# A change to a kernel

A Trainium2 kernel in raw Bass. Each change is traced through the code before it is run; then its result is given, and at the end why.

## The inputs

From the reference program:

~~~python
D_MODEL = 1024
BATCH = 1
SEQ = 512
DEPTH = 2
A_HEADS = 4
A_DK = 64
A_DV = 64
B_HEADS = 8
B_GROUPS = 2
B_HPG = B_HEADS // B_GROUPS
B_DH = 64
C_HEADS = 4
C_DH = 64
MIX_WIDTH = A_HEADS * A_DV + B_HEADS * B_DH + C_HEADS * C_DH
D_FF = 4 * D_MODEL
ROPE_THETA = 500000.0
ROT_DIM = B_DH // 4
EPS = 1e-6
NEG_BIG = -1e30
POS_BIG = 1e30
TINY = 1e-30
HGRN_CHUNK = 64
CMP_BLOCK = 32
CMP_STRIDE = 16
CMP_HIDDEN = 128
SEL_BLOCK = 64
SEL_TOPK = 16
WINDOW = 512
NSA_QBLOCK = 64
FOX_QBLOCK = 128
IN_SPLIT = (
    A_HEADS * A_DK, A_HEADS * A_DK, A_HEADS * A_DV, A_HEADS * A_DV,
    B_HEADS * B_DH,
    B_GROUPS * B_DH, B_GROUPS * B_DH,
    B_GROUPS * B_DH, B_GROUPS * B_DH,
    B_GROUPS * B_DH, B_GROUPS * B_DH,
    3 * B_HEADS,
    C_HEADS * C_DH, C_HEADS * C_DH, C_HEADS * C_DH, C_HEADS,
)
IN_WIDTH = sum(IN_SPLIT)
GRID_W = 64
Q_BLOCK = 128
A_HEAD_DIM = 64
A_ROT = A_HEAD_DIM // 4
A_Q = A_HEADS * 2 * A_HEAD_DIM
A_K = A_HEADS * 2 * A_HEAD_DIM
B_NOPE = 64
def setup_inputs(seed=0):
    out = dict(first_inputs(seed))
    for name, value in second_inputs(seed + 1).items():
        if name != "x":
            out[name + "_2"] = value
    return out
def setup_inputs(seed=0):
    import zlib
    import numpy as np
    out = dict(_drawn_inputs(seed))
    spreads = {}
    factors = {'hgrn_lb_logits': 2.873,
     'hgrn_onorm_g': 4.092,
     'nsa_qn_g': 8.0,
     'nsa_kn_g': 8.0,
     'nsa_cmp_pos': 5.445,
     'fox_qn_g': 5.579,
     'fox_kn_g': 6.067,
     'fox_fb': 27.41,
     'even_lam_q1_2': 7.242,
     'even_lam_k1_2': 8.0,
     'even_lam_q2_2': 8.0,
     'even_lam_k2_2': 6.391,
     'even_subln_g_2': 33.202,
     'even_q_norm_g_2': 8.0,
     'even_w_uq_2': 2.927,
     'even_kv_norm_g_2': 8.0,
     'odd_rel_bias_2': 43.86,
     'b_router_group_2': 6.918,
     'b_router_expert_2': 20.98}
    for name, (base, spread) in spreads.items():
        noise = np.random.default_rng([zlib.crc32(name.encode()), seed]).standard_normal(out[name].shape)
        drawn = base * np.exp(spread * noise) if base else spread * noise
        out[name] = jnp.asarray(drawn.astype(out[name].dtype))
    for name, factor in factors.items():
        out[name] = (out[name] * factor).astype(out[name].dtype)
    return out
~~~

## The kernel

This version passes the check below. Parts that the changes do not touch are left out, as marked.

~~~python
import math
from contextlib import ExitStack
import concourse.bass as bass
from concourse import mybir
F32 = mybir.dt.float32
F32R = mybir.dt.float32r
U32 = mybir.dt.uint32
ALU = mybir.AluOpType
ACT = mybir.ActivationFunctionType
AX = mybir.AxisListType
ADD, SUB, MUL, MAX, MIN = ALU.add, ALU.subtract, ALU.mult, ALU.max, ALU.min
NEG = -1e30
TINY = 1e-30
BOUND = 1e38
S, D = 512, 1024
# ... lines 16 to 78 left out
        self.h, self.step, self.n, self.at = handle, step, 0, {}
    def __call__(self, *key):
        self.n += self.step
        self.at[key] = self.n
# ... lines 83 to 101 left out
        self.S, self.real, self.e, self.seen = S, real, Null(), {}
# ... lines 103 to 105 left out
    def wait_ge(self, name, *key):
        sig = self.S[name]
        if self.counting:
            return
        value = sig.at[key]
        if self.seen.get(name, 0) < value:
            self.seen[name] = value
            self.real.wait_ge(sig.h, value)
    def wait_any(self, names, *key):
        if self.counting:
            return
        have = [n for n in names if key in self.S[n].at]
        assert have, (names, key)
        for n in have:
            self.wait_ge(n, *key)
    def then(self, name, inst, *key):
        key = key or ("step", self.S[name].n)
        inst.then_inc(*self.S[name](*key))
        self.wait_ge(name, *key)
# ... lines 125 to 131 left out
def bc(ap, axis, n):
# ... lines 133 to 135 left out
    return a.broadcast_to(sh)
# ... lines 137 to 146 left out
class Kern:
# ... lines 148 to 151 left out
        at = (nc.sbuf_base + 31) // 32 * 32
        ctx.enter_context(nc.sbuf_tensor("arena", [128, self.total], F32))
        self.mem = nc.alloc_sbuf_tensor_at("mem", [128, self.total], F32, offset=at)
        self.at, self.rounded = at, {}
# ... lines 156 to 159 left out
        self.S = Sigs(nc, ctx)
# ... lines 161 to 164 left out
    def m(self, off, n, parts=128, p0=0):
        assert off + n <= self.total, (off, n)
        return self.mem[p0:p0 + parts, off:off + n]
    def r(self, off, n):
        assert off + n <= self.total and n <= 4096, (off, n)
        if (off, n) not in self.rounded:
            self.rounded[off, n] = self.nc.alloc_sbuf_tensor_at(f"r{off}_{n}", [128, n], F32R,
# ... lines 172 to 183 left out
    def layout(self):
# ... lines 185 to 187 left out
        self.slots = [self.alloc(4096) for _ in range(3)]
# ... lines 189 to 238 left out
        self.chunks, self.where, self.before, self.freed = weight_chunks(self.A), {}, {}, {}
        held, order, at, even = {}, list(self.slots), 0, 0
# ... lines 241 to 346 left out
        self.K, self.S, self.name, self.prev = K, K.S, name, prev.name if prev else None
# ... lines 348 to 363 left out
        K = self.K
# ... lines 365 to 373 left out
        K, S = self.K, self.S
# ... lines 375 to 393 left out
    S, v = K.S, dve.e
# ... lines 395 to 408 left out
    def __init__(self, K, name, prev, lo, src=None, hi=None, first=4, ready=None):
# ... lines 410 to 412 left out
        K = self.K
# ... lines 414 to 451 left out
        self.k, self.at, self.stride = k, at, stride or n
        self.mode, self.n, self.chunk, self.hi, self.lo = mode, n, chunk, hi, lo
        self.group, self.first, self.last, self.acts, self.dves, self.gain = group, first, last, acts, dves, gain
class Dense(Stage):
    DEPTH = 4
    BANKS = ("dn_ev_a", "dn_ev_v")
    def __init__(self, K, name, prev, jobs, turn=None):
# ... lines 459 to 462 left out
        K = self.K
# ... lines 464 to 470 left out
        K = self.K
        job, kk = self.plan[i]
        o = K.spare + 1024 * ((self.p0 + i) % 4)
        n, at = job.n, job.at + kk * job.stride
# ... lines 475 to 494 left out
    def product(self, pe, i, j):
        job, kk = self.plan[i]
        _, wh, wl = self.piece(i)
# ... lines 498 to 544 left out
    def high(self, act, i):
        job, kk = self.plan[i]
        w, wh, _ = self.piece(i)
# ... lines 548 to 596 left out
        K = self.K
# ... lines 598 to 606 left out
def adds(K, n, alpha=None, factor=None):
# ... lines 608 to 620 left out
    S, e = K.S, (act or dve).e
# ... lines 622 to 687 left out
def ropes(dve, name, x, half, cs, scratch, *key):
    e, (p, t, n, _) = dve.e, x.shape
# ... lines 690 to 703 left out
class Mixer(Dense):
# ... lines 705 to 726 left out
        K, F = self.K, self.F
# ... lines 728 to 740 left out
        K, S, l = self.K, self.S, self.F.l
# ... lines 742 to 756 left out
        S = self.S
# ... lines 758 to 841 left out
        K, S, sid = self.K, self.S, self.name
# ... lines 843 to 853 left out
        K, S, sid, v = self.K, self.S, self.name, dve.e
# ... lines 855 to 865 left out
        K, S, sid = self.K, self.S, self.name
# ... lines 867 to 872 left out
        F, S = self.F, self.S
# ... lines 874 to 879 left out
        F, S, v = self.F, self.S, dve.e
# ... lines 881 to 887 left out
        F, K, v = self.F, self.K, dve.e
# ... lines 889 to 902 left out
        F, K, S, sid = self.F, self.K, self.S, self.name
# ... lines 904 to 929 left out
        F, K, S, sid, v = self.F, self.K, self.S, self.name, dve.e
# ... lines 931 to 945 left out
        F, K, S, sid = self.F, self.K, self.S, self.name
# ... lines 947 to 953 left out
        F, K, S, sid = self.F, self.K, self.S, self.name
# ... lines 955 to 968 left out
        F, S, sid, v = self.F, self.S, self.name, dve.e
# ... lines 970 to 983 left out
    def pool(self, pool):
        F, S, sid, v = self.F, self.S, self.name, pool.e
# ... lines 986 to 990 left out
        for lev in range(1, 9):
# ... lines 992 to 998 left out
            right = P2[:, :, 1, L - 1:L].broadcast_to([128, nb, L])
            left = P2[:, :, 0, L - 1:L].broadcast_to([128, nb, L])
            pool.then("hg_up", v.tensor_tensor(S2[:, :, 0, :], S2[:, :, 0, :], right, MUL))
            v.tensor_tensor(P2[:, :, 1, :], P2[:, :, 1, :], left, MUL).then_inc(*S["hg_ps"](sid, lev + 1))
    def finish_act(self, act):
# ... lines 1004 to 1006 left out
        for _ in head_norm(self.K, act, None, "ho", (self.name,), *self.result()):
            yield
    def result(self):
        K, F = self.K, self.F
        return (F.O.rearrange("p (n d) -> p n d", n=16), 16, 64, K.g[F.l]["hgrn_onorm_g"],
                self.osq.rearrange("p (n d) -> p n d", n=16), K.small[:, 32:48])
    def finish_dve(self, dve):
        K, F, S, sid, v, g = self.K, self.F, self.S, self.name, dve.e, self.G
# ... lines 1015 to 1022 left out
        for _ in norm:
# ... lines 1024 to 1034 left out
        K, F = self.K, self.F
# ... lines 1036 to 1039 left out
        S, (x, sq, ss) = self.S, self.keys()
# ... lines 1041 to 1049 left out
        K, S, l, v, (x, sq, ss) = self.K, self.S, self.F.l, dve.e, self.keys()
# ... lines 1051 to 1071 left out
    def unit(self, k, what):
        K, F = self.K, self.F
        t, c, n, gn, roped, _ = what
# ... lines 1075 to 1077 left out
    def norms(self, act, dve):
        K, units, going = self.K, self.units(), []
        eng = act or dve
        for k in range(len(units) + 1):
# ... lines 1082 to 1088 left out
            if k:
                for _ in going[k - 1]:
# ... lines 1091 to 1098 left out
        K, F, S, l = self.K, self.F, self.S, self.F.l
# ... lines 1100 to 1141 left out
        K, F, S, l = self.K, self.F, self.S, self.F.l
# ... lines 1143 to 1163 left out
        K, F, S, l, v = self.K, self.F, self.S, self.F.l, dve.e
# ... lines 1165 to 1217 left out
        S, l, v = self.S, self.F.l, dve.e
# ... lines 1219 to 1231 left out
class Causal(Stage):
    UNITS, AHEAD = 20, 5
# ... lines 1234 to 1238 left out
        self.F, self.M = F, M
        super().__init__(K, name, prev)
    def setup(self):
        K, F, W, H = self.K, self.F, self.F.W, self.K.HTo
# ... lines 1243 to 1264 left out
        self.M.osq = K.m(W, 1024)
        self.M.G = K.m(W + 1024, 1024).rearrange("p (t n) -> p t n", t=4)
        self.added = [n for n in range(self.UNITS) if not self.direct(n)]
# ... lines 1268 to 1270 left out
        for n in range(self.UNITS):
# ... lines 1272 to 1276 left out
        K.frees(("hold", F.l), "cz_b", self.name, self.UNITS - 1, 2)
    def batch(self, n):
        return (n + 2) // 4
    def closes(self, n):
        return n + 1 < self.UNITS and self.batch(n) < self.batch(n + 1)
    def ebuf(self, n):
        return n % 2 if n < 4 else 2 + n % 3
    def levels(self, n):
        return (4, 5) if n == 0 else (n + self.AHEAD,) if n + self.AHEAD < self.UNITS else ()
# ... lines 1286 to 1328 left out
    def pe_level(self, pe, n, p):
        K, S, sid = self.K, self.S, self.name
        kq, kk, q1, k1, _, _ = self.unit(n)
# ... lines 1332 to 1344 left out
    def pe_rows(self, pe, b):
        S, sid = self.S, self.name
        bank = self.claim(pe, ("m", b))
        for n in range(self.UNITS):
# ... lines 1349 to 1354 left out
    def pe_scores(self, pe, n, p):
        K, S, sid = self.K, self.S, self.name
        _, kk, q1, k1, k2, _ = self.unit(n)
        b = self.batch(n)
        pe.wait_ge("cz_row", sid, "m", b)
        pe.wait_ge("cz_dup", sid, *kk, "low", 1)
        if n:
            pe.wait_ge("cz_e", sid, n - 1, p)
        bank, row = K.bank[p], self.MR[b % 2]
        for j, c in (((0, 0),), ((1, 0), (3, 384)), ((2, 0),))[p]:
            qs, ks = slice(128 * j, 512), slice(128 * j, 128 * j + 128)
            out = bank[:, c:c + 512 - 128 * j]
            pe.e.matmul(out, k1[:, ks], q1[:, qs], start=True, stop=False)
            pe.e.matmul(out, k2[:, ks], q1[:, qs], start=False, stop=False)
            pe.e.matmul(out, self.sel[(n + 2) % 4], row[:, qs], start=False, stop=False)
            r = pe.e.matmul(bank[:, c:c + 128], self.identr, self.maskk, start=False, stop=True)
        r.then_inc(*S["cz_b"](sid, n, p))
    def pe_values(self, pe, n, t):
        S, sid = self.S, self.name
        slot, e = self.unit(n)[5], self.ebuf(n)
        if t == 0 and n >= 2:
            pe.wait_ge("cz_out", sid, n - 2)
        blocks = ((0, self.EX[e], 128 * t), (1, self.EY[e], 128 * t - 128), (2, self.EZ[e], 128 * t - 256),
                  (3, self.EY[e], 384))
        for j, src, c in blocks[0:t + 1]:
            pe.wait_ge("cz_e", sid, n, (0, 1, 2, 1)[j])
            r = pe.e.matmul(self.result(n)[:, 65 * t:65 * t + 65], src[:, c:c + 128], self.F.V[:, j, slot, :],
                            start=j == 0, stop=j == t)
        if t == 3:
            r.then_inc(*S["cz_pv"](sid, n))
# ... lines 1385 to 1387 left out
        S, sid, KC = self.S, self.name, self.F.KC
# ... lines 1389 to 1396 left out
        K, S, sid = self.K, self.S, self.name
# ... lines 1398 to 1405 left out
        S, sid = self.S, self.name
# ... lines 1407 to 1420 left out
        K, F, S, sid = self.K, self.F, self.S, self.name
# ... lines 1422 to 1428 left out
    def pe(self, pe):
        K, S, sid = self.K, self.S, self.name
# ... lines 1431 to 1441 left out
        for n in range(self.UNITS + 1):
            now, old, new = n < self.UNITS, n > 0, self.levels(n) if n < self.UNITS else ()
# ... lines 1444 to 1448 left out
            if now:
                for p in range(3):
                    self.pe_scores(pe, n, p)
            if old:
                for t in range(4):
                    self.pe_values(pe, n - 1, t)
# ... lines 1455 to 1472 left out
        sid, q = self.name, key[0] in ("q", "fq")
# ... lines 1474 to 1484 left out
    def act_exp(self, act, n):
        S, sid, e = self.S, self.name, self.ebuf(n)
        before = [m for m in range(n) if self.ebuf(m) == e]
# ... lines 1488 to 1501 left out
        F, S, sid = self.F, self.S, self.name
# ... lines 1503 to 1511 left out
    def act(self, act):
        S, sid = self.S, self.name
# ... lines 1514 to 1519 left out
        for n in range(self.UNITS):
# ... lines 1521 to 1540 left out
        sid, (his, los), ps = self.name, self.targets(key), self.ring(key)
# ... lines 1542 to 1550 left out
        S, sid, b, i = self.S, self.name, self.batch(n), (n + 2) % 4
# ... lines 1552 to 1563 left out
        F, S, sid, v = self.F, self.S, self.name, dve.e
# ... lines 1565 to 1582 left out
        K, F, S, sid, v = self.K, self.F, self.S, self.name, dve.e
# ... lines 1584 to 1617 left out
        K, F, S, sid, v = self.K, self.F, self.S, self.name, dve.e
# ... lines 1619 to 1641 left out
    def dve(self, dve):
        K, S, sid, v = self.K, self.S, self.name, dve.e
# ... lines 1644 to 1653 left out
        for n in range(self.UNITS + 1):
# ... lines 1655 to 1660 left out
            for m in self.levels(n) if n < self.UNITS else ():
# ... lines 1662 to 1666 left out
        sid, (his, los) = self.name, self.targets(key)
# ... lines 1668 to 1673 left out
        sid = self.name
# ... lines 1675 to 1695 left out
class Ffn(Dense):
    def __init__(self, K, name, prev, l, hlo, turn):
# ... lines 1698 to 1700 left out
        late = [base + 512 * i for i in range(15)] + [hlo + 6144]
        self.ah = [K.r(o, 512) for o in early[0:8] + late[0:8]]
        self.al = [K.r(o, 512) for o in early[8:16] + late[8:16]]
# ... lines 1704 to 1723 left out
        K, v = self.K, dve.e
# ... lines 1725 to 1731 left out
        S, i = self.S, 16 * job.half + 4 * job.c + j
# ... lines 1733 to 1743 left out
        S, i, v = self.S, 16 * job.half + 4 * job.c + j, dve.e
# ... lines 1745 to 1757 left out
    def __init__(self, K, l, names, off, other=None):
        self.K, self.l, self.names = K, l, (names, l)
        self.gb, self.bb = K.m(off, 1024), K.m(off + 1024 if other is None else other, 1024)
    def load(self, sp):
        for b, n in ((self.gb, "_g_2"), (self.bb, "_b_2")):
            sp.e.dma_start(b, self.K.A[self.names[0] + n][self.l].partition_broadcast(128)).then_inc(
                *self.K.S["d_ln"](self.names))
class Out(Dense):
    def __init__(self, K, name, prev, chunk, hi, lo, alpha=None, turn=None):
        lo = lo if callable(lo) else K.block(lo)
        jobs = [Job("tok", 512, (*chunk, n), K.block(hi), lo, n, **adds(K, n, alpha)) for n in range(2)]
        super().__init__(K, name, prev, jobs, turn)
class Even:
    def __init__(self, K):
        o, H = K.L0, K.HTo
        def rows(at, n, t=4):
            return K.m(o + at, n).rearrange("p (t n) -> p t n", t=t)
        self.QK, self.V = rows(0, 4096), rows(4096, 2048)
        self.LH, self.LL = (K.r(o + at, 1536).rearrange("p (k n) -> p k n", k=3) for at in (4096, 7808))
        self.LC, self.lo = rows(6144, 1664), o + 9344
        self.MIX = rows(9344, 2048)
        self.KF = K.m(o + 13440, 3072).rearrange("p (t h d) -> p t h d", t=4, h=8)
        self.UQ = K.m(o + 16512, 3072).rearrange("p (q t n) -> p q t n", q=4, t=4)
        self.VB = rows(19584, 2048)
        self.squared = [K.m(o + 13440 + 256 * i, 256) for i in range(8)]
        c = o + 21664
        self.r2, self.sg = K.m(c, 128).rearrange("p (t n) -> p t n", t=4), K.m(c + 128, 128)
        self.lam4 = K.m(c + 256, 256).rearrange("p (w n) -> p w n", w=4)
        self.qg, self.kg, self.lam = K.m(c + 512, 2), K.m(c + 520, 1), K.m(c + 528, 8)
        self.f = K.m(c + 536, 8).rearrange("p (w t) -> p w t", w=2)
        self.SUM, self.krs = K.m(c + 544, 128), K.m(c + 672, 192)
        self.c, self.r0, self.ss, self.var = (K.m(c + 864 + 16 * i, 16) for i in range(4))
        self.scratch = K.m(o + 7808, 1536)
        self.heads = [[K.m(o + 6144 + 1024 * i + 512 * w, 512) for w in range(2)] for i in range(2)]
        self.pairs = [[[K.r(o + at + 512 * w, 512)[0:96, :] for w in range(4)] for at in ats]
# ... lines 1793 to 1799 stand in the diff
        A = K.A
        self.loads = [(self.lam4[:, i, :], A[f"even_lam_{n}_2"][0].partition_broadcast(128))
                      for i, n in enumerate(("q1", "k1", "q2", "k2"))]
        self.loads += [(self.sg, A["even_subln_g_2"][0].partition_broadcast(128)), (K.m(c, 128), A["c_rope2"]),
                       (self.qg, A["even_q_norm_g_2"]), (self.kg, A["even_kv_norm_g_2"])]
    def mixed_lo(self, k):
        return self.mixed[k][1]
class EvenProj(Dense):
    def __init__(self, K, name, prev, M):
        self.M = M
        hi, lo = K.block(K.HTo), K.block(M.lo)
        def scaled(w, *pieces):
            def acts(act, st, job, j, ps):
                if j % 2 == 0:
                    for dst, view in pieces:
                        r = act.e.activation(dst(j), view(ps), ACT.Copy, scale=M.f[:, w, j:j + 1])
                    r.then_inc(*st.S["dn_ev_a"](st.name, job.group, j))
            def dves(dve, st, job, j, ps):
                if j % 2:
                    for dst, view in pieces:
                        r = dve.e.tensor_scalar(dst(j), view(ps), M.f[:, w, j:j + 1], None, MUL)
                    r.then_inc(*st.S["dn_ev_v"](st.name, job.group, j))
            return {"acts": acts, "dves": dves}
        def part(p):
            return lambda ps: ps.rearrange("p (h d) -> p h d", h=4)[:, :, 64 * p:64 * p + 64]
        def plain(c, n, g, dst):
            return Job("tok", n, ("even", c), hi, lo, g, **copies(dst))
        jobs = [plain(3, 416, 0, lambda j: M.LC[:, j, :]), plain(0, 512, 1, lambda j: M.QK[:, j, 0:512])]
        for i in range(2):
            jobs.append(Job("tok", 384, ("mla",), lambda kk: M.LH[:, kk, :], lambda kk: M.LL[:, kk, :], 2 + i, gain=M.qg,
                            k=2, at=384 * i, stride=768, **scaled(
                                0, (lambda j, i=i: M.UQ[:, 2 * i:2 * i + 2, j, :],
                                    lambda ps: ps.rearrange("p (q n) -> p q n", q=2)))))
# ... lines 1833 to 1852 left out
        K, M, S = self.K, self.M, self.S
# ... lines 1854 to 1867 left out
    def act_beside(self, act, i):
        K, M, S = self.K, self.M, self.S
# ... lines 1870 to 1885 left out
        if i == 15:
            act.wait_ge("ev_v", "dots")
            act.e.activation(M.lam[:, 0:2], M.lam[:, 0:2], ACT.Exp).then_inc(*S["ev_a"]("lam"))
# ... lines 1889 to 1894 left out
    def dve_beside(self, dve, i):
        K, M, S, v = self.K, self.M, self.S, dve.e
        lam, lam_init = M.lam, 0.8 - 0.6 * math.exp(-0.3 * 0)
# ... lines 1898 to 1903 left out
        if i == 12:
# ... lines 1905 to 1911 left out
            v.tensor_reduce(lam[:, 0:2], pv[:, :, 0, :], AX.X, ADD).then_inc(*S["ev_v"]("dots"))
# ... lines 1913 to 1915 left out
        if i == 16:
            dve.wait_ge("ev_a", "lam")
            dve.then("ev_v", v.tensor_tensor(lam[:, 2:3], lam[:, 1:2], lam[:, 0:1], SUB))
            dve.then("ev_v", v.tensor_scalar(lam[:, 2:3], lam[:, 2:3], -lam_init, None, ADD))
# ... lines 1920 to 1925 left out
            for g in (2, 3):
                self.out(dve, g)
            for p in range(4):
                x = M.UQ[:, p].rearrange("p t (h d) -> p t h d", h=2)[:, :, :, 64:96]
                ropes(dve, "ev_v", x, 16, M.r2, M.scratch[:, 384 * p:384 * p + 384], "uq", p)
        if i == 25:
            self.out(dve, 1)
            ropes(dve, "ev_v", M.QK[:, :, 0:512].rearrange("p t (n d) -> p t n d", n=8), 8, K.rope, M.scratch, "q")
        if i == 30:
            self.out(dve, 6)
            ropes(dve, "ev_v", M.QK[:, :, 512:1024].rearrange("p t (n d) -> p t n d", n=8), 8, K.rope, M.scratch[:, 768:],
                  "k")
        if i == 33:
            dve.wait_ge("ev_k", "rope")
            dve.wait_ge("em_t", "even_mix", "k", 0)
            v.tensor_copy(M.heads[0][1], K.bank[0][:, :]).then_inc(*S["em_lo"]("even_mix", "k", 0))
    def pool(self, pool):
        M = self.M
        pool.wait_end(self.entered)
        pool.wait_ge("ev_v", "kr", "roped")
        pool.e.tensor_copy(M.KF[:, :, :, 64:96], bc(M.LC[:, :, 384:416], 2, 8)).then_inc(*self.S["ev_k"]("rope"))
class EvenMix(Stage):
    UNITS = 32
    def __init__(self, K, name, prev, M):
        self.M = M
        super().__init__(K, name, prev)
    def setup(self):
        self.due, self.claims = {}, []
        for h in (1, 2, 3):
            for i, what in enumerate("kq"):
                self.due[4 * h - 3 + i] = (what, h)
        for h in range(8):
# ... lines 1958 to 1972 stand in the diff
            return M.T[n % 4], n - 4
# ... lines 1974 to 1980 stand in the diff
        return tuple((self.K.bank[3 + m], (n - 1, m) if n > 16 else (14 + m, 0)) for m in range(2))
    def out(self, g):
        return self.K.bank[5 + g % 2]
    def sums(self, s):
        return self.M.SUM[:, s:s + 1]
    def negm(self, s):
        return self.M.SUM[:, 64 + s:65 + s]
    def pair(self, h):
        return self.M.pairs[h // 2 % 2][h % 2]
    def lately(self, eng, what, h):
        last = {"k": 2 * 4 * (h - 1) - 1, "q": 2 * 4 * (h - 1) - 1}.get(what)
        if what in ("mk", "mq"):
            last = {0: None, 1: 31, 2: 39, 3: 47}[h // 2]
        if last is not None and last > 0:
            eng.wait_ge("at_qk", self.name, last)
    def freed(self, eng, key):
        eng.wait_ge("em_hi" if key[0] == "q" else "em_lo", self.name, *key)
    def pe_turn(self, pe, key):
        K, M, S, (what, h) = self.K, self.M, self.S, key
        i = self.claims.index(key)
        if i:
            self.freed(pe, self.claims[i - 1])
        if what == "x":
            pe.wait_ge("em_v", self.name, "mixed", h)
        for t in range(4):
            if what in "kq":
                c = 128 * h + (512 if what == "k" else 0)
                src = M.QK[:, t, c:c + 128]
            elif what == "x":
                src = M.MIX[:, t, 128 * h:128 * h + 128]
            elif what == "mk":
                src = M.KF[:, t, h, :]
            else:
                src = M.UQ[:, h // 2, t, 96 * (h % 2):96 * (h % 2) + 96]
            n = 96 if what[0] == "m" else 128
            r = pe.e.transpose(K.bank[7][0:n, 128 * t:128 * t + 128], src, K.ident)
        r.then_inc(*S["em_t"](self.name, what, h))
    def pe_scores(self, pe, n):
        K, M, S, sid, (g, t) = self.K, self.M, self.S, self.name, divmod(n, 4)
        qs = slice(128 * t, 128 * t + 128)
        for m in range(2):
            if n < 16:
                pe.wait_ge("em_hi", sid, "q", g)
                pe.wait_ge("em_lo", sid, "k", g)
            else:
                for what in ("mk", "mq"):
                    pe.wait_ge("em_lo", sid, what, 2 * (g - 4) + m)
            s = 2 * n + m
            if s >= 3:
                pe.wait_ge("at_exp", sid, s - 3)
            bank = K.bank[s % 3][:, :]
            if n < 16:
                q, k = M.heads[g % 2]
                rows = slice(64 * m, 64 * m + 64)
                r = pe.e.matmul(bank, q[rows, qs], k[rows, :], start=True, stop=True)
            else:
                qh, ql, kh, kl = self.pair(2 * (g - 4) + m)
                r = mm(pe.e, bank, [(qh[:, qs], kh), (qh[:, qs], kl), (ql[:, qs], kh)])
            r.then_inc(*S["at_qk"](sid, s))
    def pe_weights(self, pe, n):
        K, S, sid = self.K, self.S, self.name
        for m, (bank, before) in zip(self.maps(n), self.turned(n)):
            if n < 16:
                pe.wait_ge("em_c", sid, n)
            else:
                pe.wait_ge("em_n", sid, n, m)
            if before[0] >= 0:
                pe.wait_any(("at_ev_a", "at_ev_v"), sid, *before)
            for i in range(4):
                c = slice(128 * i, 128 * i + 128)
                r = pe.e.transpose(bank[:, c], self.ebuf(n, m)[0][:, c], K.ident)
            r.then_inc(*S["at_turn"](sid, n, m))
    def pe_values(self, pe, n):
        K, M, S, sid, (g, t) = self.K, self.M, self.S, self.name, divmod(n, 4)
        if t == 0 and g >= 2:
            if g < 6:
                pe.wait_ge("em_hi", sid, "raw", g - 2)
            else:
                pe.wait_ge("em_lo", sid, "x", g - 2)
        for m in self.maps(n):
            pe.wait_any(("at_ev_a", "at_ev_v"), sid, n, m)
        o, c = self.out(g), slice(128 * t, 128 * t + 128)
        for j in range(4):
            ks = slice(128 * j, 128 * j + 128)
            if n < 16:
                r = pe.e.matmul(o[:, c], self.tbuf(n, 0)[0][:, ks], M.V[:, j, 128 * g:128 * g + 128], start=j == 0,
                                stop=j == 3)
            else:
                for m in range(2):
                    h = 2 * (g - 4) + m
                    r = pe.e.matmul(o[64 * m:64 * m + 64, c], M.VB[:, j, 64 * h:64 * h + 64],
                                    self.tbuf(n, m)[0][:, ks], start=j == 0, stop=j == 3, skip_group_check=True)
# ... lines 2073 to 2087 stand in the diff
            return
        self.lately(act, what, h)
        act.wait_ge("em_t", sid, what, h)
        ps, scale = K.bank[7], {"q": 0.125, "mq": 96.0 ** -0.5}.get(what, 1.0)
        if what == "q":
            dst = M.heads[h % 2][0]
        elif what == "x":
            dst = M.mixed[h][0]
        else:
            dst, ps = self.pair(h)[0 if what == "mq" else 2], ps[0:96]
        act.e.activation(dst, ps[:, :], ACT.Copy, scale=scale).then_inc(*S["em_hi"](sid, what, h))
# ... lines 2099 to 2107 stand in the diff
                if before is not None and before >= 0:
# ... lines 2109 to 2122 stand in the diff
                if g < 4:
                    act.e.activation(M.MIX[:, :, 128 * g:128 * g + 128],
                                     self.out(g)[:, :].rearrange("p (t d) -> p t d", t=4),
# ... lines 2126 to 2132 stand in the diff
                self.follow.begin_act(act, 3)
    def dve_turned(self, dve, key):
        K, M, S, sid, v, (what, h) = self.K, self.M, self.S, self.name, dve.e, key
        ps = K.bank[7]
        if what == "q":
            return
        self.lately(dve, what, h)
        if what == "k":
            dve.wait_ge("em_t", sid, what, h)
            r = v.tensor_copy(M.heads[h % 2][1], ps[:, :])
        else:
            dve.wait_ge("em_hi", sid, what, h)
            if what == "x":
                r = v.tensor_tensor(M.mixed[h][1], ps[:, :], M.mixed[h][0].bitcast(F32), SUB)
            elif what == "mk":
                _, _, hi, lo = self.pair(h)
                r = v.tensor_tensor(lo, ps[0:96, :], hi.bitcast(F32), SUB)
            else:
                hi, lo, _, _ = self.pair(h)
                r = v.scalar_tensor_tensor(lo, ps[0:96, :], 96.0 ** -0.5, hi.bitcast(F32), MUL, SUB)
        r.then_inc(*S["em_lo"](sid, what, h))
    def dve_maximum(self, dve, s):
        dve.wait_ge("at_qk", self.name, s)
        dve.e.tensor_reduce(self.negm(s), self.K.bank[s % 3][:, :], AX.X, MAX,
                            negate=True).then_inc(*self.S["at_max"](self.name, s))
    def dve_sums(self, dve, n):
        M, S, sid, v = self.M, self.S, self.name, dve.e
        dve.wait_ge("at_exp", sid, 2 * n + 1)
# ... lines 2161 to 2188 stand in the diff
                r.then_inc(*S["em_v"](sid, "mixed", h))
# ... lines 2190 to 2212 stand in the diff
                v.tensor_tensor(M.mixed[g][1], self.out(g)[:, :], M.mixed[g][0].bitcast(F32),
                                SUB).then_inc(*S["em_lo"](sid, "x", g))
            self.dve_norm(dve, n)
            if n == 33:
                self.follow.begin_dve(dve, 3)
    def pool(self, pool):
# ... lines 2219 to 2234 stand in the diff
        pool.wait_ge("em_hi", sid, "raw", h)
        pool.e.tensor_tensor(M.sq[h].rearrange("p (t d) -> p t d", t=4), x, x, MUL).then_inc(*S["em_q"](sid, h))
# ... lines 2237 to 2244 stand in the diff
        super().__init__(K, name, prev, lo, src=src, ready=ready)
    def parts(self, u):
        t = u // 2
        if self.into:
            yield (lambda hs: hs[u % 2].rearrange("p k (c r) -> p k r c", r=8)[:, :, 2 * t:2 * t + 2, :],
                   self.ps(u).rearrange("p k (r c) -> p k r c", r=2))
            return
        turned = self.ps(u).rearrange("p k (c r) -> p k r c", r=8)
        for c0, first, n in ((16 * t + 8, 0, 16),) if t < 3 else ((56, 0, 8), (0, 8, 8)):
            yield (lambda hs, c0=c0, n=n: hs[u % 2].rearrange("p k (r c) -> p k r c", r=8)[:, :, :, c0:c0 + n],
                   turned[:, :, :, first:first + n])
    def act_unit(self, act, u):
        act.wait_ge("nx_turn", self.name, u)
        for place, ps in self.parts(u):
            r = act.e.activation(place(self.hr), ps, ACT.Copy)
        r.then_inc(*self.S["nx_hi"](self.name, u))
    def dve_unit(self, dve, u):
        dve.wait_ge("nx_hi", self.name, u)
        for place, ps in self.parts(u):
            r = dve.e.tensor_tensor(place(self.lr), ps, place(self.hr).bitcast(F32), SUB)
        r.then_inc(*self.S["nx_lo"](self.name, u))
class Odd(Stage):
    UNITS = 32
    @staticmethod
    def memory(K):
        o = K.L0
        return (K.m(o, 8192).rearrange("p (t n) -> p t n", t=4),
                K.m(o + 8192, 4160).rearrange("p (t h d) -> p t h d", t=4, h=16))
    @staticmethod
    def jobs(K, lo):
        S, (QK, V) = K.S, Odd.memory(K)
        def shifted(c):
            def acts(act, st, job, j, ps):
# ... lines 2278 to 2293 left out
    def setup(self):
        K = self.K
        o, self.QK, self.V = K.L0 + 12352, *self.memory(K)
        self.tiles = []
        for at in (o, o + 3072, K.HTo):
# ... lines 2299 to 2305 left out
        self.due = {}
        for k in range(2, 16):
            self.due.setdefault(max(0, 2 * k - 5), []).append(k)
# ... lines 2309 to 2321 left out
        K, S, sid, (hp, keys) = self.K, self.S, self.name, (k // 2, k % 2 == 0)
# ... lines 2323 to 2328 left out
    def pe_scores(self, pe, n):
        K, S, sid, (h, half) = self.K, self.S, self.name, divmod(n, 2)
        q, k1, k2 = self.tiles[h // 2 % 3][h % 2]
        pe.wait_ge("cz_lo", sid, h // 2 * 2 + 1)
        pe.wait_ge("cz_dup", sid, h // 2, h % 2)
        if n >= 3:
            pe.wait_ge("at_max", sid, n - 3)
        for u in (2 * half, 2 * half + 1):
            o = K.bank[n % 3][:, 256 * (u % 2):256 * (u % 2) + 256]
            qs = q[:, 128 * u:128 * u + 128]
            for c, k0, w in ((0, 128 * u, 256),) if u < 3 else ((0, 384, 128), (128, 0, 128)):
                for i, k in enumerate((k1, k2)):
                    r = pe.e.matmul(o[:, c:c + w], qs, k[:, k0:k0 + w], start=i == 0, stop=i == 1)
        r.then_inc(*S["at_qk"](sid, n))
    def pe_weights(self, pe, n):
        K, S, sid = self.K, self.S, self.name
        pe.wait_ge("at_exp", sid, n)
        if n >= 2:
            pe.wait_any(("at_ev_a", "at_ev_v"), sid, n - 2)
        for i in range(4):
            c = slice(128 * i, 128 * i + 128)
            r = pe.e.transpose(K.bank[3 + n % 2][:, c], self.Eb[n % 3][:, c], K.ident)
        r.then_inc(*S["at_turn"](sid, n))
    def pe_values(self, pe, n):
        K, S, sid, (h, half) = self.K, self.S, self.name, divmod(n, 2)
        pe.wait_any(("at_ev_a", "at_ev_v"), sid, n)
        if n == 0:
            pe.wait_ge("od_one", sid)
        if half == 0 and h >= 2:
            pe.wait_ge("at_fin", sid, h - 2)
        for u in (2 * half, 2 * half + 1):
            for i in range(2):
                w = self.Tb[n % 3][:, 256 * (u % 2) + 128 * i:256 * (u % 2) + 128 * i + 128]
                r = pe.e.matmul(self.out(h)[:, 65 * u:65 * u + 65], w, self.V[:, (u + i) % 4, h, :], start=i == 0,
                                stop=i == 1)
        r.then_inc(*S["at_pv"](sid, n))
    def out(self, h):
        return self.K.bank[5 + h % 2]
    def pe(self, pe):
# ... lines 2368 to 2370 left out
        for n in range(self.UNITS + 4):
            for k in self.due.get(n, ()):
                self.pe_turn(pe, k)
            if n < self.UNITS:
                self.pe_scores(pe, n)
            if 0 <= n - 2 < self.UNITS:
                self.pe_weights(pe, n - 2)
            if n >= 4:
                self.pe_values(pe, n - 4)
    def act_high(self, act, k):
        S, sid, (hp, keys) = self.S, self.name, (k // 2, k % 2 == 0)
# ... lines 2382 to 2388 left out
    def act(self, act):
        S, sid = self.S, self.name
# ... lines 2391 to 2393 left out
        for ph, n in lagged(self.UNITS, 0, 2):
            if ph == 0:
                for k in self.due.get(n, ()):
# ... lines 2397 to 2411 left out
        S, sid, (hp, keys) = self.S, self.name, (k // 2, k % 2 == 0)
# ... lines 2413 to 2419 left out
    def dve(self, dve):
        K, S, sid, v = self.K, self.S, self.name, dve.e
# ... lines 2422 to 2424 left out
        for ph, n in lagged(self.UNITS, 0, 2, 5):
            h, half = divmod(n, 2)
            if ph == 0:
# ... lines 2428 to 2437 left out
                for k in self.due.get(n, ()):
# ... lines 2439 to 2452 left out
    def pool(self, pool):
        S, sid = self.S, self.name
        pool.wait_end(self.prev)
        pool.then("od_one", pool.e.memset(self.V[:, :, :, 64], 1.0), sid)
        for hp in range(8):
# ... lines 2458 to 2460 left out
            for i in range(2):
                rows, other = slice(64 * i, 64 * i + 64), slice(64 - 64 * i, 128 - 64 * i)
                _, k1, k2 = self.tiles[hp % 3][i]
                pool.then("cz_dup", pool.e.tensor_copy(k1[other, :], k2[rows, :].bitcast(F32)))
                pool.then("cz_dup", pool.e.tensor_copy(k2[other, :], k1[rows, :].bitcast(F32)), sid, hp, i)
class OutRoute(Out):
    def __init__(self, K, name, prev, l, chunk, lo, source=None):
        self.l, self.source = l, source
        self.gains = Gains(K, l, "ln1", K.o1 + 6144)
        super().__init__(K, name, prev, chunk, K.HTo, lo, alpha=ALPHA)
    def setup(self):
        super().setup()
        K, o, o1 = self.K, self.K.L0, self.K.o1
# ... lines 2474 to 2504 left out
        K, S, l, A = self.K, self.S, self.l, self.K.A
# ... lines 2506 to 2559 left out
        S = self.S
# ... lines 2561 to 2574 left out
        K, S, l = self.K, self.S, self.l
# ... lines 2576 to 2582 left out
    def act_turned(self, act, t):
        K, S, l = self.K, self.S, self.l
        if t >= 2:
            act.wait_ge("rt_p", l, "logits", t - 2)
        for half in range(2):
            act.wait_ge("rt_p", l, "turn", t, half)
            act.e.activation(self.XT[t % 2][:, 4 * half:4 * half + 4, :], self.turned(t, half),
                             ACT.Copy).then_inc(*S["rt_x"](l, t, half))
# ... lines 2591 to 2600 left out
    def act(self, act):
        S, l = self.S, self.l
        super().act(act)
        self.act_root(act, 0)
        self.act_turned(act, 0)
        for t in range(1, 4):
            self.act_root(act, t)
            self.act_turned(act, t)
# ... lines 2609 to 2616 left out
        K, S, l, v = self.K, self.S, self.l, dve.e
# ... lines 2618 to 2638 left out
        K, S, sid, v = self.K, self.S, self.name, dve.e
# ... lines 2640 to 2683 left out
        K, S, l, v = self.K, self.S, self.l, dve.e
# ... lines 2685 to 2723 left out
        K, S, l, v, oh = self.K, self.S, self.l, dve.e, self.oh
# ... lines 2725 to 2755 left out
        K, S, l, sid = self.K, self.S, self.l, self.name
# ... lines 2757 to 2771 left out
class Experts(Stage):
# ... lines 2773 to 2777 left out
    def setup(self):
        K, o1, l = self.K, self.K.o1, self.l
# ... lines 2780 to 2795 left out
        self.place = {(e, i): n for n, (_, e, i) in enumerate(self.turns)}
# ... lines 2797 to 2817 left out
        K, name = self.K, ("moe", self.l, e, i // 4)
# ... lines 2819 to 2823 left out
        S, l = self.S, self.l
# ... lines 2825 to 2831 left out
    def pe_up(self, pe, e):
        K, S, l = self.K, self.S, self.l
        for i in range(8):
# ... lines 2835 to 2841 left out
            _, wh, wl = self.piece(e, i)
# ... lines 2843 to 2847 left out
    def pe_down(self, pe, e):
        K, S, l = self.K, self.S, self.l
# ... lines 2850 to 2852 left out
        for i in range(8, 12):
            pe.wait_ge("ex_wl", l, e, i)
            _, wh, wl = self.piece(e, i)
# ... lines 2856 to 2881 left out
    def act_high(self, act, n):
        _, e, i = self.turns[n]
# ... lines 2884 to 2886 left out
        w, wh, _ = self.piece(e, i)
        act.e.activation(wh, w, ACT.Copy).then_inc(*self.S["ex_wh"](self.l, e, i))
    def act_turned(self, act, e):
        for half in range(2):
            act.wait_ge("ex_turn", self.l, e, half)
            act.e.activation(self.XH[e % 2][:, 4 * half:4 * half + 4, :], self.turned(half),
                             ACT.Copy).then_inc(*self.S["ex_xh"](self.l, e, half))
# ... lines 2894 to 2910 left out
    def act(self, act):
# ... lines 2912 to 2914 left out
        self.act_turned(act, 0)
        for n, (c, _, i) in enumerate(self.turns):
# ... lines 2917 to 2921 left out
            if i == 0 and c:
                self.act_turned(act, c)
# ... lines 2924 to 2930 left out
    def dve_low(self, dve, n):
        _, e, i = self.turns[n]
# ... lines 2933 to 2950 left out
    def dve(self, dve):
# ... lines 2952 to 2955 left out
        for n, (c, _, i) in enumerate(self.turns):
# ... lines 2957 to 3248 left out
~~~

## The check

Each version is built for the chip and then run in the instruction-level simulator with its race detector on. The run must end, and the outputs must be finite and agree with the reference within bounds. A version can fail by a data race, a semaphore race, a deadlock, NaN or inf, wrong values, a read of memory that it has not written, or a refusal by the build. The simulator fills memory that was never written with NaN and refuses most reads of bytes that still belong to an earlier tile.

## Change 1, to the kernel above

~~~diff
--- before.py
+++ after.py
@@ -1793,7 +1793,8 @@
                       for ats in ((0, 2048), (11392, 6144))]
         self.E = [K.m(at, 512) for at in [K.spare + 512 * i for i in range(4)] + [o + 8192, o + 8704]]
         self.T = [K.m(K.spare + 2048 + 512 * i, 512) for i in range(4)]
-        self.late = [K.m(o + 512 * i, 512) for i in range(8)]
+        self.late_t = [K.m(o + 512 * i, 512) for i in range(4)]
+        self.late_e = [K.m(o + at + 512 * i, 512) for at, n in ((13440, 6), (2048, 2)) for i in range(n)]
         self.sq = [K.m(H + 512 * i, 512) for i in range(4)]
         self.mixed = [(K.block(H)(k), K.r(o + (22760 + 512 * k if k < 4 else 13440 + 768 * k), 512))
                       for k in range(8)]
@@ -1958,15 +1959,17 @@
             for i, what in enumerate(("mk", "mq")):
                 self.due[11 + 2 * h + i] = (what, h)
         for h in range(4):
-            self.due[27 + h] = ("x", h)
+            self.due[28 + h] = ("x", h)
         self.claims = [self.due[n] for n in sorted(self.due)]
+    def on_dve(self, n):
+        return n % 2 == 0
     def maps(self, n):
         return (0,) if n < 16 else (0, 1)
     def ebuf(self, n, m):
         M = self.M
         if n < 28:
             return M.E[n % 3 * 2 + m], n - 3
-        return M.late[n % 2 * 2 + m], n - 2 if n >= 30 else None
+        return M.late_e[2 * (n - 28) + m], None
     def tbuf(self, n, m):
         M = self.M
         if n < 16:
@@ -1974,7 +1977,7 @@
         i = n % 2 * 2 + m
         if n < 28:
             return M.T[i], n - 2 if n >= 18 else 12 + i
-        return M.late[4 + i], n - 2 if n >= 30 else None
+        return M.late_t[i], n - 2 if n >= 30 else None
     def turned(self, n):
         if n < 16:
             return ((self.K.bank[3 + n % 2], (n - 2, 0)),)
@@ -2073,15 +2076,15 @@
         r.then_inc(*S["at_pv"](sid, n))
     def pe(self, pe):
         pe.wait_end(self.prev)
-        for n in range(self.UNITS + 4):
+        for n in range(self.UNITS + 5):
+            if n < self.UNITS:
+                self.pe_scores(pe, n)
             if n in self.due:
                 self.pe_turn(pe, self.due[n])
-            if n < self.UNITS:
-                self.pe_scores(pe, n)
-            if 0 <= n - 2 < self.UNITS:
-                self.pe_weights(pe, n - 2)
-            if n >= 4:
-                self.pe_values(pe, n - 4)
+            if 0 <= n - 3 < self.UNITS:
+                self.pe_weights(pe, n - 3)
+            if n >= 5:
+                self.pe_values(pe, n - 5)
     def act_turned(self, act, key):
         K, M, S, sid, (what, h) = self.K, self.M, self.S, self.name, key
         if what == "k":
@@ -2099,9 +2102,7 @@
     def act(self, act):
         K, M, S, sid = self.K, self.M, self.S, self.name
         act.wait_end(self.prev)
-        for n in range(self.UNITS + 5):
-            if n in self.due:
-                self.act_turned(act, self.due[n])
+        for n in range(self.UNITS + 6):
             for m in range(2) if n < self.UNITS else ():
                 s, (e, before) = 2 * n + m, self.ebuf(n, m)
                 act.wait_ge("at_max", sid, s)
@@ -2109,14 +2110,16 @@
                     act.wait_ge("at_turn", sid, before, self.maps(before)[-1])
                 act.e.activation(e, K.bank[s % 3][:, :], ACT.Exp, bias=self.negm(s),
                                  accum_out=self.sums(s)).then_inc(*S["at_exp"](sid, s))
-            u = n - 2
+            if n in self.due:
+                self.act_turned(act, self.due[n])
+            u = n - 3
             if 0 <= u < self.UNITS:
                 dst, before = self.tbuf(u, 0)
                 act.wait_ge("at_turn", sid, u, 0)
                 if before is not None and before >= 0:
                     act.wait_ge("at_pv", sid, before)
                 act.e.activation(dst, self.turned(u)[0][0][:, :], ACT.Copy).then_inc(*S["at_ev_a"](sid, u, 0))
-            u = n - 5
+            u = n - 6
             if u >= 0 and u % 4 == 3:
                 g = u // 4
                 act.wait_ge("at_pv", sid, u)
@@ -2126,7 +2129,7 @@
                                      ACT.Copy).then_inc(*S["em_hi"](sid, "raw", g))
                 else:
                     act.e.activation(M.mixed[g][0], self.out(g)[:, :], ACT.Copy).then_inc(*S["em_hi"](sid, "x", g))
-            if n == 24:
+            if n == 25:
                 act.wait_ge("em_v", sid, "var")
                 act.e.activation(M.var, M.var, ACT.Sqrt).then_inc(*S["em_a"](sid, "root"))
             if n == 33:
@@ -2161,28 +2164,32 @@
         if n < 16:
             c = M.c[:, n:n + 1]
             dve.then("em_v", v.reciprocal(c, self.sums(2 * n + 1)))
-            v.tensor_scalar(c, c, self.sums(2 * n), M.lam[:, 2:3], MUL, MUL).then_inc(*S["em_r"](sid, n))
+            r = v.tensor_scalar(c, c, self.sums(2 * n), M.lam[:, 2:3], MUL, MUL)
+            if self.on_dve(n):
+                dve.then("em_v", r)
+            else:
+                r.then_inc(*S["em_r"](sid, n))
         else:
             r = M.SUM[:, 2 * n:2 * n + 2]
             v.reciprocal(r, r).then_inc(*S["em_r"](sid, n))
     def dve_norm(self, dve, n):
         M, S, sid, v = self.M, self.S, self.name, dve.e
-        if 10 <= n <= 22 and n % 4 == 2:
+        if 11 <= n <= 23 and n % 4 == 3:
             h = n // 4 - 2
             dve.wait_ge("em_q", sid, h)
             dve.then("em_v", v.tensor_reduce(M.ss[:, 4 * h:4 * h + 4], M.sq[h].rearrange("p (t d) -> p t d", t=4), AX.X, ADD))
-        if n == 23:
+        if n == 24:
             s0 = M.SUM[:, 0:32].rearrange("p (n m) -> p n m", m=2)[:, :, 0]
             dve.then("em_v", v.reciprocal(M.r0, s0))
             dve.then("em_v", v.tensor_tensor(M.var, M.r0, M.r0, MUL))
             dve.then("em_v", v.tensor_tensor(M.var, M.var, M.ss, MUL))
             v.tensor_scalar(M.var, M.var, 1.0 / 128, 1e-6, MUL, ADD).then_inc(*S["em_v"](sid, "var"))
-        if n == 25:
+        if n == 26:
             dve.wait_ge("em_a", sid, "root")
             dve.then("em_v", v.reciprocal(M.var, M.var))
             dve.then("em_v", v.tensor_tensor(M.var, M.var, M.r0, MUL))
-        if n in (25, 26):
-            for h in (2 * n - 50, 2 * n - 49):
+        if n in (26, 27):
+            for h in (2 * n - 52, 2 * n - 51):
                 for t in range(4):
                     x = M.MIX[:, t, 128 * h:128 * h + 128]
                     r = v.scalar_tensor_tensor(x, x, M.var[:, 4 * h + t:4 * h + t + 1], M.sg, MUL, MUL)
@@ -2190,23 +2197,26 @@
     def dve(self, dve):
         K, M, S, sid, v = self.K, self.M, self.S, self.name, dve.e
         dve.wait_end(self.prev)
-        for n in range(self.UNITS + 5):
+        for n in range(self.UNITS + 6):
             if n < self.UNITS:
                 self.dve_maximum(dve, 2 * n)
             if 1 <= n <= self.UNITS:
                 self.dve_sums(dve, n - 1)
             if n < self.UNITS:
                 self.dve_maximum(dve, 2 * n + 1)
+            if 1 <= n <= 16 and self.on_dve(n - 1):
+                (e0, _), (e1, _) = self.ebuf(n - 1, 0), self.ebuf(n - 1, 1)
+                v.scalar_tensor_tensor(e0, e1, M.c[:, n - 1:n], e0, MUL, ADD).then_inc(*S["em_c"](sid, n - 1))
             if n in self.due:
                 self.dve_turned(dve, self.due[n])
-            u = n - 2
+            u = n - 3
             if 16 <= u < self.UNITS:
                 dst, before = self.tbuf(u, 1)
                 dve.wait_ge("at_turn", sid, u, 1)
                 if before is not None:
                     dve.wait_ge("at_pv", sid, before)
                 v.tensor_copy(dst, self.turned(u)[1][0][:, :]).then_inc(*S["at_ev_v"](sid, u, 1))
-            u = n - 5
+            u = n - 6
             if u >= 16 and u % 4 == 3:
                 g = u // 4
                 dve.wait_ge("em_hi", sid, "x", g)
@@ -2219,16 +2229,20 @@
         M, S, sid = self.M, self.S, self.name
         pool.wait_end(self.prev)
         for n in range(16):
-            if n >= 8 and n % 4 == 0:
+            if n in (9, 13):
                 self.pool_square(pool, n // 4 - 2)
-            pool.wait_ge("em_r", sid, n)
-            (e0, _), (e1, _) = self.ebuf(n, 0), self.ebuf(n, 1)
-            pool.then("em_n", pool.e.tensor_scalar(e1, e1, M.c[:, n:n + 1], None, MUL), sid, n)
-            pool.e.tensor_tensor(e0, e0, e1, ADD).then_inc(*S["em_c"](sid, n))
+            if not self.on_dve(n):
+                self.pool_combine(pool, n)
         for n in range(16, self.UNITS):
-            if n in (16, 19):
+            if n in (17, 20):
                 self.pool_square(pool, n // 3 - 3)
             self.pool_divide(pool, n)
+    def pool_combine(self, pool, n):
+        M, S, sid = self.M, self.S, self.name
+        pool.wait_ge("em_r", sid, n)
+        (e0, _), (e1, _) = self.ebuf(n, 0), self.ebuf(n, 1)
+        pool.then("em_n", pool.e.tensor_tensor(e1, e1, M.c[:, n:n + 1].broadcast_to([128, 512]), MUL), sid, n)
+        pool.e.tensor_tensor(e0, e0, e1, ADD).then_inc(*S["em_c"](sid, n))
     def pool_square(self, pool, h):
         M, S, sid = self.M, self.S, self.name
         x = M.MIX[:, :, 128 * h:128 * h + 128]
@@ -2237,8 +2251,8 @@
     def pool_divide(self, pool, n):
         pool.wait_ge("em_r", self.name, n)
         for m in range(2):
-            e = self.ebuf(n, m)[0]
-            pool.e.tensor_scalar(e, e, self.sums(2 * n + m), None, MUL).then_inc(*self.S["em_n"](self.name, n, m))
+            e, r = self.ebuf(n, m)[0], self.sums(2 * n + m).broadcast_to([128, 512])
+            pool.e.tensor_tensor(e, e, r, MUL).then_inc(*self.S["em_n"](self.name, n, m))
 class ColumnTurn(Turn):
     def __init__(self, K, name, prev, lo, src, into, ready=None):
         self.into = into
~~~

### Trace

1. The diff, hunk by hunk.
 - Buffers: `late` (o+0..4096) becomes `late_t` (o+0..2048) and `late_e` (o+13440..16512, then o+2048..3072).
 - `due`: "x" turns move from 27..30 to 28..31; `on_dve(n)` is true for even n.
 - `ebuf`/`tbuf`: units 28..31 take `late_e[2*(n-28)+m]` with no predecessor, and `late_t[i]`.
 - `pe`: scores come before the turn; weights lag 3 (was 2), values lag 5 (was 4).
 - `act`: exps before the turn; evacuations lag 3, output copies lag 6; the root moves to n = 25.
 - `dve_sums`: even units wait on `em_v` instead of raising `em_r`.
 - `dve_norm`: each step moves one later.
 - `dve`: a new `scalar_tensor_tensor` combines even units and raises `em_c`; lags 3 and 6.
 - `pool`: only odd units combine; squares move by one; per-partition scalars become broadcast tensors in `tensor_tensor`.

2. Do the late buffers overwrite live data? `KF` is o+13440..16512, exactly six 512-word buffers. Its last PE read is turn "mk", h = 7, at step 11+14 = 25. ACT's `act_turned` for it executes `act.wait_ge("em_t", sid, what, h)` before ACT reaches exp 28. The region o+2048..3072 belongs to pair 5, last read by scores 27 (s = 55). Exp 62 waits `at_max` 62, which follows `at_qk` 62. `late_t` covers pair 4, also read through scores 27; ACT and DVE write it after `at_turn` 28, behind those matmuls, and the Trainium skill's TensorE page states that matmuls complete in program order. `mixed[4][1]` starts at 13440+3072 = 16512, where `KF` ends. Closed.

3. Does the E ring of three still turn with weights at lag 3? Exp n waits `at_turn` n-3, issued in PE step n after scores n and turn n. Scores n wait at most `at_exp` 2n-2, from ACT step n-1. Turn n waits the preceding claim's release, from an earlier step. Weights n-3 wait the evacuation of unit n-5 (ACT step n-2), or of unit n-4 when n-3 exceeds 16 (step n-1). For that schedule there is no cycle, provided the combine signal for n-3 arrives; that signal is step 6.

4. Do the reordered turns and lags hold? "mk" h = 2 at n = 15 waits `at_qk` 31, which scores 15 raise just before the turn; h = 4 at 19 waits 39, and h = 6 at 23 waits 47. Scores 28 need pairs 6 and 7, turned at 23..26. The "x" turns at 28..31 wait "mixed", raised by DVE at 26 and 27. For values with g = 6 (PE step 29), `em_lo` x 4 comes at DVE step 25. The root at ACT 25 follows "var" at DVE 24, and DVE 26 waits for it. The Pool squares at 17 and 20 give `n // 3 - 3` = 2 and 3; at 9 and 13 `n // 4 - 2` gives 0 and 1. All close.

5. Are the new operands legal and ordered? The DVE combine reads E buffers after `dve.wait_ge("at_exp", sid, 2 * n + 1)` and reads `c` after `dve.then("em_v", r)`, so the same-engine read is protected. Pool broadcasts are SBUF operands of shape [128, 512]; no PSUM reaches Pool. For odd units Pool waits `em_r`, raised by the final write of `c`. For n at least 16, `em_r` is raised for every unit, even ones included. Closed.

6. Who raises `em_c`, and what does PE wait for? Two engines now raise one name:
 - DVE: `.then_inc(*S["em_c"](sid, n - 1))` for units 0, 2, ..., 14.
 - Pool: `.then_inc(*S["em_c"](sid, n))` for units 1, 3, ..., 15.
 PE executes `pe.wait_ge("em_c", sid, n)` for every n below 16. The printed signal body is `self.n += self.step` followed by `self.at[key] = self.n`, with a single handle `self.h`. The call receives only the key, no engine. `wait_ge` takes `sig.at[key]` and waits on `sig.h`. Therefore the target for a unit is its place in the tracing order of both engines' calls, on one semaphore.

7. Can the tracing order be 0, 1, 2, ...? `dve` and `pool` of `EvenMix` are ordinary methods without a `yield`, each looping through all its units. When each is called, its eight `em_c` calls are made in one run, before or after the other's eight. The driver that chooses which is first is left out, so both orders are followed, with step 1 per compute increment.
 - DVE first: units 0, 2, ..., 14 get 1..8, and units 1, 3, ..., 15 get 9..16.
 - Pool first: odd units get 1..8, and even units get 9..16.
 By contrast, the copies split between ACT and DVE have two names, `at_ev_a` and `at_ev_v`, and a `wait_any`. `em_c` has no such split.

8. DVE first, run by hand. PE step 3: weights 0 wait for 1; DVE's unit 0 supplies it. PE step 4: weights 1 wait for 9. ACT exp 3 may run, since `at_turn` 0 has come. Exp 4 needs `at_turn` 1, behind the wait for 9. Hence the units with both exps done are 0, 1, 2 and 3, and `dve_sums` can finish only those. `em_c` can receive DVE 0 and 2, and Pool 1 and 3: total 4. PE waits for 9, ACT waits for PE, DVE waits for `at_exp` of unit 4 at step 5, and Pool waits for `em_r` 5. Nothing can move.

9. Pool first, run by hand. Weights 0 wait for 9 at PE step 3. Exp 3 waits `at_turn` 0. Only units 0, 1 and 2 are finished, so `em_c` reaches at most 3. The same circular wait closes one unit earlier.

10. Is this perhaps reported as a semaphore race instead? Increments for unit 1 (Pool) and unit 2 (DVE) are not mutually ordered: Pool waits only on `em_r` 1, while DVE proceeds. A detector inspecting increments from two engines could object before the queues stop. Yet the wait for 9 is never met at all, whichever increment lands first, and the wait for 1 in the DVE-first order is met by unit 0: Pool 1 starts only after an `em_r` that DVE raises behind that combine. The stall does not depend on timing.

11. Weighing. Memory reuse, lags and operands close. The shared `em_c` is the fault: its numbering is blockwise by engine, while PE wants alternate units, and the three-deep E ring permits no more than four combines before the ninth is demanded. The hang is certain in either tracing order; a semaphore-race report on the same two-engine counter is the second possibility. The forecast is a deadlock at the first or second weight transpose of `EvenMix`.

Verdict before the run: it deadlocks (chance of passing: 5 in 100).

### Result

The version deadlocked.

~~~text
DeadlockException: Deadlock detected!
simulate(): machine quiescent with 37 timeline(s) still parked — deadlock:
  core 0 I-15292: parked on SemWait { wait: SyncWait { sync_type: semaphore, id: 192, ant_name: Some("em_r"), wait_mode: sem_ge_imm, wait_value: Some(2), wait_reg: None }, receive_overhead_ns: 35 }
  core 0 I-15409: parked on SemWait { wait: SyncWait { sync_type: semaphore, id: 194, ant_name: Some("em_c"), wait_mode: sem_ge_imm, wait_value: Some(9), wait_reg: None }, receive_overhead_ns: 29 }
[cut]
~~~

## Trying a fix

Steps 6, 7 and 9 found this. The `em_c` wait for 9 is PE's for unit 0, under Pool-first numbering; the `em_r` wait for 2 is Pool's for unit 3, whose exps never run. DVE's combines need their own counter; `em_v` is already DVE's.

~~~diff
--- before.py
+++ after.py
@@ -2045,5 +2045,5 @@
         for m, (bank, before) in zip(self.maps(n), self.turned(n)):
             if n < 16:
-                pe.wait_ge("em_c", sid, n)
+                pe.wait_any(("em_c", "em_v"), sid, n)
             else:
                 pe.wait_ge("em_n", sid, n, m)
@@ -2207,5 +2207,5 @@
             if 1 <= n <= 16 and self.on_dve(n - 1):
                 (e0, _), (e1, _) = self.ebuf(n - 1, 0), self.ebuf(n - 1, 1)
-                v.scalar_tensor_tensor(e0, e1, M.c[:, n - 1:n], e0, MUL, ADD).then_inc(*S["em_c"](sid, n - 1))
+                v.scalar_tensor_tensor(e0, e1, M.c[:, n - 1:n], e0, MUL, ADD).then_inc(*S["em_v"](sid, n - 1))
             if n in self.due:
                 self.dve_turned(dve, self.due[n])
~~~

Each key `(sid, n)` now lies on one counter: even units on DVE's `em_v`, odd ones on Pool's `em_c`. Each is numbered in its engine's own order, so weights 0 can run and the E ring turns. Added `em_v` counts are consistent with its keyed waits, whose targets come from the same count. The risk is a second fault behind the early stall, in the late buffers or in the left-out handover to the following stage; the printed orders close. Chance of passing: 82 in 100.

The patched version passed the check.

The pass confirms that a separate counter for each producer of the combines ends the stall, and the check found no second fault behind it; the patched version was not run on a chip. The patch cures the fault. With it PE waits once for each unit, and the even combines merely share `em_v` with other DVE steps. It gives up nothing of the change, and the printed code shows no other place to mend.

## Why change 1 failed

The rule is in the printed signal body: `self.n += self.step` and `self.at[key] = self.n` number a name's calls in tracing order, so targets rise in the consumer's order when one engine raises the name in that order. Before the change Pool alone raised `em_c`, unit by unit. A chip would be expected to hang as well (not run): the Trainium skill's page on debugging hangs lists unsatisfiable semaphore waits as a cause.

The trace in hindsight. Step 6 decided it. Step 7 followed both orders because the driver is left out; the printed `em_r` 2 settles it for step 9, since DVE first would leave Pool waiting for `em_r` 3. So the stall is at the first weight transpose, narrowing step 11's "first or second".

Step 8 has a false detail in the order not taken: "DVE waits for `at_exp` of unit 4 at step 5". There `self.dve_maximum(dve, 2 * n)` comes first and waits for `at_qk` 10, which PE never issues.

Step 10's semaphore race was not what was reported; the patched version lacks that two-producer counter. The memory and lag checks of steps 2 to 5 fit its pass. Step 3 has one slip at its boundary: `(n - 1, m) if n > 16 else (14 + m, 0)` makes map 1 of weights 16 wait for unit 15, so unit n-4 is already waited for when n-3 is 16; its evacuation is still in ACT step n-1, so the conclusion stands.

To carry over. When a change splits the increments of one semaphore between two engines, and a helper numbers targets in tracing order, list each key's target and compare it with the order in which the consumer waits. With such a helper, units interleaved between two engines, for which the consumer waits one by one, need one name per producer, unless the targets are numbered and the increments ordered as the consumer waits.
